# A change to a kernel

A Trainium2 kernel in raw Bass. Each change is traced through the code before it is run; then its result is given, and at the end why.

## The inputs

From the reference program:

~~~python
D_MODEL = 1024
BATCH = 1
SEQ = 1024
DEPTH = 1
DEC_BATCH = 8
DEC_SEQ = 4
PAST_LEN = 1024
PAGE_SIZE = 128
D_MIX = D_MODEL
D_A = D_MIX // 2
A_GROUPS = 8
A_GDIM = D_A // A_GROUPS
CHUNK = 128
D_B = D_MIX - D_A
NSA_HEADS = 8
HEAD_DIM = D_B // NSA_HEADS
NSA_KV_HEADS = 2
HPG = NSA_HEADS // NSA_KV_HEADS
KV_DIM = NSA_KV_HEADS * HEAD_DIM
CMP_LEN = 32
CMP_STRIDE = 16
CMP_HID = 2 * HEAD_DIM
SEL_BLOCK = 64
SEL_TOP = 16
WINDOW = 512
QBLOCK = 128
REL_BUCKETS = 32
REL_MAX_DIST = 128
MEM_LEN = 256
XA_HEADS = 4
XA_HEAD_DIM = D_MODEL // XA_HEADS
D_FF = 2816
CONV_W = 3
D_IN = 2 * D_A + D_B + 6 * KV_DIM + 3 * NSA_HEADS
NORM_EPS = 1e-6
NEG_INF = -1e30
FORCE_BONUS = 1e4
kernel_name = 'nsa_gmlp_hybrid_step'
~~~

## The kernel

This version passes the check below. Parts that the changes do not touch are left out, as marked.

~~~python
import math
from contextlib import ExitStack
import numpy as np
import concourse.bass as bass
from concourse import mybir
F32 = mybir.dt.float32
F32R = mybir.dt.float32r
I32 = mybir.dt.int32
ALU = mybir.AluOpType
ACT = mybir.ActivationFunctionType
AX = mybir.AxisListType
P = 128
D = 1024
KD = D // P
SEQ = 1024
NS, TS = 8, 4
T = SEQ + NS * TS
# ... lines 18 to 20 left out
DA = 512
AG, AGD = 8, 64
H, HKV, HPG, HD = 8, 2, 4, 64
KV = HKV * HD
# ... lines 25 to 37 left out
TMW = 2 * DA + 2 * KV + 3 * H
VECS, VECW = 2048, 768
# ... lines 40 to 46 stand in the diff
O_TMP = O_VT + TILES * 2 * KV
O_CP = O_TMP + 2 * D
TOP = O_CP + 63 + 128 + 504 + 1024 + 1
def rows_of(t):
    return P if t < TILES - 1 else SROWS
class Chain:
    def __init__(self, eng, sem):
        self.eng, self.sem, self.n = eng, sem, 0
    def __call__(self, ins):
        self.n += 1
        ins.then_inc(self.sem, 1)
        self.eng.wait_ge(self.sem, self.n)
PIECES = [(0, FREE3), (FREE3, 2 * FREE3), (2 * FREE3, T)]
class FeatureNorm:
    def __init__(self, nc, K, tag, x, gain, pieces, sq, root, bank, adds=3, chunks=KD):
        S = K.sem
        self.chunks, self.halves = chunks, chunks // 4
        self.nc, self.K, self.x, self.gain, self.pieces, self.sq, self.r, self.bank, self.adds = \
            nc, K, x, gain, pieces, sq, root, bank, adds
        self.squared, self.summed, self.total, self.std = (S(f"{tag}_{n}") for n in ("squares", "sums", "total", "std"))
        self.rstd, self.scaled, self.linked = (S(f"{tag}_{n}") for n in ("rstd", "scaled", "dve"))
    def square(self, act, p, h):
        a, b = self.pieces[p]
        if h == 0 and p >= len(self.sq):
            act.wait_ge(self.total, p + 1 - len(self.sq))
        self.nc.scalar.activation(self.sq[p % len(self.sq)][:, 4 * h:4 * h + 4, 0:b - a], self.x[:, 4 * h:4 * h + 4, a:b],
                                  ACT.Square).then_inc(self.squared, 1)
    def add_up(self, dve, p):
        a, b = self.pieces[p]
        sq = self.sq[p % len(self.sq)]
        dve.wait_ge(self.squared, self.halves * (p + 1))
        for i in range(self.adds):
            w = self.chunks >> (i + 1)
            if i:
                dve.wait_ge(self.linked, (self.adds - 1) * p + i)
            add = self.nc.vector.tensor_tensor(sq[:, 0:w, 0:b - a], sq[:, 0:w, 0:b - a], sq[:, w:2 * w, 0:b - a], ALU.add)
            add.then_inc(self.linked if i + 1 < self.adds else self.summed, 1)
    def spread(self, pe, p):
        a, b = self.pieces[p]
        pe.wait_ge(self.summed if self.adds else self.squared, p + 1 if self.adds else self.halves * (p + 1))
        if p:
            pe.wait_ge(self.std, p)
        n = self.chunks >> self.adds
        for c in range(n):
            last = self.nc.tensor.matmul(self.bank[:, 0:b - a], self.K.ones[:, :], self.sq[p % len(self.sq)][:, c, 0:b - a],
                                         start=c == 0, stop=c == n - 1)
        last.then_inc(self.total, 1)
    def root(self, act, p, free=None):
        a, b = self.pieces[p]
        act.wait_ge(self.total, p + 1)
        if p >= len(self.r):
            act.wait_ge(*(free or (self.scaled, p - 1)))
        self.nc.scalar.activation(self.r[p % len(self.r)][:, 0:b - a], self.bank[:, 0:b - a], ACT.Sqrt, bias=self.K.eps[:, 0:1],
                                  scale=1.0 / (P * self.chunks)).then_inc(self.std, 1)
    def invert(self, dve, p):
        a, b = self.pieces[p]
        r = self.r[p % len(self.r)][:, 0:b - a]
        dve.wait_ge(self.std, p + 1)
        self.nc.vector.reciprocal(r, r).then_inc(self.rstd, 1)
        dve.wait_ge(self.rstd, p + 1)
    def scale(self, dve, p, dst):
# ... lines 108 to 113 left out
def gather(sp, K, half, name, first=0, count=NS // 2):
# ... lines 115 to 128 left out
def gating_operands(K, I):
    tmp = K.top[:, O_TMP:O_TMP + 2 * D]
    cp = K.top[:, O_CP:TOP]
    ws = tmp[:, 2 * DA:].rearrange("p (g t) -> p g t", g=AG)
# ... lines 133 to 137 left out
def mixer_parts(nc):
    WR = TMW - 2 * DA
    with ExitStack() as mem:
        sb = lambda name, shape, side="left": mem.enter_context(nc.sbuf_tensor(name, shape, F32R, side=side))
# ... lines 142 to 145 left out
        low, high = sb("mix_x_low", [P, KD, T], "right"), sb("mix_x_high", [P, KD, T], "right")
# ... lines 147 to 151 left out
    return high, low, wv, wr, early, late
def output_parts(nc):
    with ExitStack() as mem:
        sb = lambda name, shape: mem.enter_context(nc.sbuf_tensor(name, shape, F32R))
        x3_high, x3_low = sb("out_x_high", [P, 4, T]), sb("out_x_low", [P, 4, T])
        sb("out_pad", [P, O_VT - 8 * T])
        w_high, w_low = sb("out_w_high", [P, 2, D]), sb("out_w_low", [P, 2, D])
    return x3_high, x3_low, w_high, w_low
def mixer_inputs(nc, K, I, O):
    S = K.sem
    GROUPS = [(0, 384), (384, 768), (768, T)]
    WR = TMW - 2 * DA
    CHUNKS = 4 + KD
    L = VECS + VECW
    high, low, wv, wr, early, late = K.mix_parts
    rstd = K.big[:, O_HT + 2 * KD * T:O_HT + 2 * KD * T + T]
    x, m, fm, vt = K.x_all, K.top[:, O_M:O_FM], K.top[:, O_FM:O_VT], K.top[:, O_VT:O_TMP]
# ... lines 169 to 172 left out
    sq = [m[:, v_at + 1536:v_at + 1536 + KD * 384].rearrange("p (c n) -> p c n", c=KD)]
    oh, vec = fm[:BUCKETS + 1, 0:L], fm[:H, L:2 * L]
    lng, lnb = tmp[:, 0:DA], tmp[:, DA:2 * DA]
    ws = tmp[:, 2 * DA:].rearrange("p (g t) -> p g t", g=AG)
# ... lines 177 to 192 left out
    f_high, f_low, done, taken, u_made = S("fm_w_high"), S("fm_w_low"), S("fm_product"), S("fm_taken"), S("u_made")
    oh_came, product, rows, stored = S("bias_came"), S("bias_product"), S("bias_rows"), S("bias_dram")
    cuts = [(a, min(a + 512, L)) for a in range(0, L, 512)]
    def landing(i):
# ... lines 197 to 204 left out
    with nc.Block() as block:
        @block.sync
        def _(sp):
            def weights(i):
                if i in (2, 3, 4, 5) or i >= 8:
                    sp.wait_ge(f_low, i - 1)
                sp.dma_start(landing(i), I["w_fm"][i]).then_inc(f_came[i % 2 + (2 if i >= 6 else 0)], 16)
# ... lines 212 to 277 left out
        def _(pe):
# ... lines 279 to 309 left out
            def bias(b):
# ... lines 311 to 366 left out
        def _(act):
# ... lines 368 to 372 left out
            def weights(i):
                act.wait_ge(f_came[i % 2 + (2 if i >= 6 else 0)], 16 * ((i if i < 6 else i - 6) // 2 + 1))
                nc.scalar.activation(part(i, 0), landing(i), ACT.Copy).then_inc(f_high, 1)
# ... lines 376 to 559 left out
    for to, of in [(w2[v], I["w_cmp2"][v]) for v in range(2)] + [(pe_t[v], I["pe_cmp"][v]) for v in range(2)] + \
                  [(b1, I["b_cmp1"]), (b2k, I["b2k"]), (b2v, I["b2v"].to_broadcast([P, P]))]:
        sp.dma_start(to, of).then_inc(K.cmp_came, 16)
def compress_phase(nc, K, I):
    S = K.sem
# ... lines 565 to 572 left out
    first, hidden, second, out, biased = S("cmp_first"), S("cmp_hidden"), S("cmp_second"), S("cmp_out"), S("cmp_bias")
    pe_w1, summed, vch = S("cmp_pe_product"), S("cmp_pe_sums"), S("cmp_dve")
    terms = ar[:, 16384:18432].rearrange("p (q h) -> p q h", h=P)
    c = K.x_tail
    ones, sums = c[:, 168:169], [c[:, 320 + P * v:320 + P * (v + 1)] for v in range(2)]
# ... lines 578 to 708 left out
    for to, of in [(K.big[:, O_HT + 12288:O_HT + 12288 + I["oh_s"].shape[1]], I["oh_s"]), (dq, I["dq"]), (gm, I["gmat"]),
                   (mn, I["mask_new"]), (mw, I["mask_win"]), (ovl[:NCMP], I["overlap"]), (jj, I["jidx"])] + \
                  [(t4[32 * q:32 * q + 32, :], I["rel_bias"]) for q in range(4)]:
        sp.dma_start(to, of).then_inc(K.sample_came, 16)
    for half in range(2):
# ... lines 714 to 716 left out
def sample_attention(nc, K, I):
    S = K.sem
# ... lines 719 to 735 left out
    pready, turned, ptaken, pv, otaken = S("sa_probs"), S("sa_turned"), S("sa_pt"), S("sa_pv"), S("sa_o")
# ... lines 737 to 741 left out
    with nc.Block() as block:
# ... lines 743 to 753 left out
        def _(pe):
# ... lines 755 to 760 left out
            def score(half):
# ... lines 762 to 765 left out
                for kind in range(6):
                    for n in range(4):
                        s = 4 * half + n
                        bank, a, keys = ((2, 64, K.KCS[:, s, :]), (2, 0, K.FM[:, 6, SEQ:T]), (2, 32, K.FM[:, 7, SEQ:T]),
# ... lines 770 to 924 left out
def prompt_attention(nc, K, I):
    S = K.sem
    ar = K.big[:, O_HT:BIG]
    first = K.first_strips
# ... lines 929 to 938 left out
    turned, copied, pv, o_taken = S("pa_turned"), S("pa_turned_taken"), S("pa_pv"), S("pa_o_taken")
# ... lines 940 to 954 left out
    with nc.Block() as block:
# ... lines 956 to 1029 left out
        def _(dve):
            def add(out, scores, bias, least):
# ... lines 1032 to 1039 left out
            def close(n, g):
# ... lines 1041 to 1043 left out
                top = 992 + P * i
# ... lines 1045 to 1077 left out
        def _(act):
# ... lines 1079 to 1097 left out
            def out(n):
                j, i = STEPS[n]
                act.wait_ge(pv, n + 1)
                nc.scalar.activation(K.BT[:, j, i * P:(i + 1) * P], K.bank[7][:, (n % 4) * P:(n % 4 + 1) * P], ACT.Copy).then_inc(o_taken, 1)
# ... lines 1102 to 1110 left out
                    exp(m, 1)
def mix_output(nc, K, I, O, mkt, mv, qx):
    S = K.sem
    M, FM = K.top[:, O_M:O_FM], K.top[:, O_FM:O_VT]
    in_high, in_low = K.mix_parts[0], K.mix_parts[1]
    x3_high, x3_low, w_high, w_low = K.out_parts
    xg = K.memory
    landing = [FM[:, 6336 + D * u:6336 + D * (u + 1)] for u in range(2)]
    ring = [K.mem_first, landing[0], landing[1], K.top[:, O_VT + D:O_VT + 2 * D], K.top[:, O_VT + 3 * D:O_VT + 4 * D]]
    acc = K.top[:, O_VT + 4 * D:O_VT + 4 * D + T]
    x_sq = [FM[:, 4 * T + T * u:4 * T + T * (u + 1)] for u in range(2)]
    spare = K.big[:, O_HT + 2 * KD * T:BIG]
    r_tok = spare[:, 704:712]
    mem_r = K.memory_std
    gated = FeatureNorm(nc, K, "gated", K.U, K.gains[:, 1, 0:4], PIECES,
# ... lines 1126 to 1135 left out
    w_came, w_split, w_made = [S(f"out_w{u}") for u in range(2)], S("out_w_high"), S("out_w_low")
    ht_high, ht_low = S("out_in_high"), S("out_in_low")
    wo_done, added, x_high, x_low = S("wo_product"), S("wo_added"), S("xq_in_high"), S("xq_in_low")
    squared, summed, total, std, inverted = S("xa_squares"), S("xa_sums"), S("xa_total"), S("xa_std"), S("xa_inverted")
    q_done, q_taken = S("xq_product"), S("xq_taken")
    BANKS = [(0, 1, 6), (7, 2, 3)]
# ... lines 1142 to 1152 left out
    with nc.Block() as block:
# ... lines 1154 to 1173 left out
        def _(act):
            def weights(n):
                act.wait_ge(w_came[n % 2], 16 * (n // 2 + 1))
                if n == 1:
                    act.wait_ge(mem_done, 14)
                if n >= 2:
                    freed(act, n - 2)
                nc.scalar.activation(w_high[:, n % 2], landing[n % 2], ACT.Copy).then_inc(w_split, 1)
# ... lines 1182 to 1206 left out
            for j in range(4):
                h, t = j // 2, j % 2
                nc.scalar.activation(mv[:, t, h * 512:(h + 1) * 512], K.bank[2 + j][:, :], ACT.Copy,
                                     scale=r_tok[:, 4 * t:4 * t + 1]).then_inc(mv_taken, 1)
# ... lines 1211 to 1288 left out
        def _(pe):
# ... lines 1290 to 1300 left out
            def terms(n, k, x, high, low):
                a, b = PIECES[x]
                ws = slice(k * P, (k + 1) * P)
                for m, (wt, h) in enumerate(((w_high, high), (w_high, low), (w_low, high))):
                    last = nc.tensor.matmul(K.bank[BANKS[n % 2][x]][:, 0:b - a], wt[:, n % 2, ws], h[:, a:b],
                                            start=k + m == 0, stop=k == KD - 1 and m == 2)
                return last
# ... lines 1308 to 1343 left out
            def spread(p):
                a, b = PIECES[p]
                pe.wait_ge(summed, KD - 1)
                if p == 2:
                    pe.wait_ge(std, 1)
                nc.tensor.matmul(K.bank[4 + p % 2][:, 0:b - a], K.ones[:, :], acc[:, a:b], start=True, stop=True).then_inc(total, 1)
# ... lines 1350 to 1361 left out
            for n in range(KD + 1, N):
                pe.wait_ge(w_made, n + 1)
                for x in range(3):
# ... lines 1365 to 1368 left out
                    if n == KD + 1 and x == 0:
                        spread(2)
class CrossSample:
    def __init__(self, K):
        S = K.sem
# ... lines 1374 to 1382 stand in the diff
        self.tmp = big[:, O_HT + 2 * KD * T:O_HT + 2 * KD * T + 1544]
        assert O_FM + 12288 + 2048 <= TOP
        self.k_came, self.v_came = ([S(f"xs_{x}{n}") for n in range(NS)] for x in "kv")
        self.zeroed, self.q_ready = S("xs_zeroed"), S("xs_q")
    def load_keys(self, sp, I, n):
        sp.dma_start(self.kr[n], I["mem_kt"][n]).then_inc(self.k_came[n], 16)
    def load_values(self, sp, I, n):
        sp.dma_start(self.vr[n], I["mem_v"][n].rearrange("(m p) n -> p m n", p=P)).then_inc(self.v_came[n], 16)
def cross_prompt(nc, K, I, qx, mkt, mv, sample):
    S = K.sem
# ... lines 1393 to 1398 left out
    turned, taken, pv, o_taken, vch = S("xp_turned"), S("xp_turned_taken"), S("xp_pv"), S("xp_o_taken"), S("xp_dve")
    with nc.Block() as block:
# ... lines 1401 to 1407 left out
        def _(pool):
            nc.gpsimd.memset(sample.qbd, 0.0).then_inc(sample.zeroed, 1)
# ... lines 1410 to 1451 left out
        def _(dve):
# ... lines 1453 to 1469 left out
            dve.wait_ge(sample.zeroed, 1)
            for c in range(KD):
                nc.vector.tensor_copy(sample.qbd[:, c, :, 4 * (c // 2):4 * (c // 2) + 4],
                                      qx[:, c, SEQ:T].rearrange("p (n q) -> p n q", n=NS)).then_inc(sample.q_ready, 1)
            for t in range(n):
                for b in range(2):
                    dve.wait_ge(turned, 2 * t + b + 1)
                    if t >= 2:
                        dve.wait_ge(pv, 2 * (t - 1))
# ... lines 1479 to 1485 left out
        def _(act):
# ... lines 1487 to 1495 left out
            def out(t):
                for b in range(2):
                    act.wait_ge(pv, 2 * t + b + 1)
                    nc.scalar.activation(K.HT[:, 4 * b:4 * b + 4, t * P:(t + 1) * P],
                                         K.bank[6 + b][:, :].rearrange("p (c n) -> p c n", c=4), ACT.Copy).then_inc(o_taken, 1)
            exp(0)
            exp(1)
            for t in range(n):
                if t:
                    out(t - 1)
# ... lines 1506 to 1558 stand in the diff
                last.then_inc(o_turned, 1)
# ... lines 1560 to 1565 stand in the diff
                nc.vector.tensor_scalar(st[:, 1:2], st[:, 0:1], -(XHD ** -0.5), None, ALU.mult).then_inc(neg, 1)
                dve.wait_ge(exps, half + 1)
                link(nc.vector.reciprocal(st[:, 3:4], st[:, 2:3]))
# ... lines 1569 to 1576 stand in the diff
                    last = nc.vector.tensor_copy(K.HT[:, c, SEQ + 16 * half:SEQ + 16 * half + 16].rearrange("p (n q) -> p n q", n=4), src)
                link(last)
        @block.scalar
        def _(act):
            for half in range(2):
                act.wait_ge(neg, half + 1)
                if half:
# ... lines 1584 to 1593 stand in the diff
    landing = sb("ff_weights", [P, 2, D])
    sq = sb("ff_squares", [P, KD, FREE3])
    w_high = sb("ff_weights_high", [P, 2, D], F32R)
    w_low = sb("ff_weights_low", [P, 2, D], F32R, side="right")
    a_high, a_low = sb("ff_act_high", [P, SLOTS, T], F32R, side="right"), sb("ff_act_low", [P, SLOTS, T], F32R, side="right")
    d_landing = sb("ff_down", [P, D], side="right")
    d_high, d_low = sb("ff_down_high", [P, 2, D], F32R, side="right"), sb("ff_down_low", [P, 2, D], F32R, side="right")
    ext, ct = sb("ff_row", [P, 1074], side="right")[:, :], sb("ff_conv", [P, T], side="right")[:, :]
    cpt = sb("ff_small", [P, 848], side="right")
    root = [K.x_tail[:, 256:608], K.x_tail[:, 608:960], sb("ff_root", [P, FREE3], side="right")[:, :]]
    prev = cpt[:, 0:FC * 16].rearrange("p (c n) -> p c n", c=FC)
    co = cpt[:, 352:352 + FC * 18].rearrange("p (c n) -> p c n", c=FC)
    cwb = cpt[:, 752:752 + FC * 4].rearrange("p (c n) -> p c n", c=FC)
# ... lines 1607 to 1614 stand in the diff
    conv_done, gelu_done, vch = S("ff_conv_done"), S("ff_gelu"), S("ff_dve")
    act_made, act_split, act_low = S("ff_act"), S("ff_act_high_made"), S("ff_act_low_made")
    d_came, d_split, d_low_made = S("ff_down_came"), S("ff_down_high_made"), S("ff_down_low_made")
    down_done, down_taken = S("ff_down_product"), S("ff_down_taken")
    norm = FeatureNorm(nc, K, "fin", K.XT, K.gains[:, 5, :], ENDS, [sq], root[:2], K.bank[5])
    end_sq, end_sum = S("fin_end_squares"), S("fin_end_sums")
    E = len(ENDS) - 1
    PRODUCTS = 3 * KD
# ... lines 1623 to 1625 left out
    def down_place(c):
        if c >= FC - 2:
            return w_high[:, c % 2, :], w_low[:, c % 2, :]
        return d_high[:, c % 2, :], d_low[:, c % 2, :]
    parts = [(p, c, c + (4 if p < E else 2)) for p in range(E + 1) for c in range(0, KD, 4 if p < E else 2)]
# ... lines 1631 to 1637 stand in the diff
            sp.dma_start(cwb, I["conv_wb"]).then_inc(small, 16)
            sp.dma_start(d_landing[:, :], I["w_down"][0]).then_inc(d_came, 16)
# ... lines 1640 to 1646 stand in the diff
                        if d < FC:
                            sp.wait_ge(d_low_made, d)
                            sp.dma_start(d_landing[:, :], I["w_down"][d]).then_inc(d_came, 16)
            sp.wait_ge(conv_done, FC)
            sp.dma_start(O["conv"], co).then_inc(K.out_sem, 16)
            for n, (p, c, e) in enumerate(parts):
                a, b = ENDS[p]
                sp.wait_ge(norm.scaled, n + 1)
                sp.dma_start(O["y"][:, c:e, a:b], K.XT[:, c:e, a:b]).then_inc(K.out_sem, 16)
            sp.wait_ge(K.out_sem, 16 * K.outs(1 + len(parts)))
# ... lines 1657 to 1663 stand in the diff
                h, l = down_place(c)
                nc.gpsimd.tensor_tensor(l, d_landing[:, :], h, ALU.subtract).then_inc(d_low_made, 1)
            def activation(c):
                pool.wait_ge(act_split, c + 1)
                nc.gpsimd.tensor_tensor(a_low[:, c % SLOTS], ct, a_high[:, c % SLOTS], ALU.subtract).then_inc(act_low, 1)
            weights(0, 0)
# ... lines 1670 to 1681 left out
        def _(pe):
            def products(c, s, x):
                a, b = PIECES[x]
                for k in range(KD):
                    ws = slice(k * P, (k + 1) * P)
                    for n, (wt, h) in enumerate(((w_high, high), (w_high, low), (w_low, high))):
                        last = nc.tensor.matmul(K.bank[3 * s + x][:, 0:b - a], wt[:, s, ws], h[:, k, a:b],
                                                start=k + n == 0, stop=k == KD - 1 and n == 2)
# ... lines 1690 to 1696 stand in the diff
                    last.then_inc(done, 1)
            def down_part(bank, p, o, chunks, first, end):
                a, b = p
                at = slice(o * P, (o + 1) * P)
                for e, c in enumerate(chunks):
# ... lines 1702 to 1706 left out
            def down(g):
                pe.wait_ge(act_low, 2 * g + 2)
                pe.wait_ge(d_low_made, 2 * g + 2)
                for p in range(3):
                    for o in range(KD):
# ... lines 1712 to 1714 left out
                        down_part(K.bank[6 + n % 2], PIECES[p], o, (2 * g, 2 * g + 1), True, True).then_inc(down_done, 1)
            def last_down():
# ... lines 1717 to 1726 left out
                for p in range(len(ENDS)):
                    for o in range(KD):
# ... lines 1729 to 1733 left out
                        if p and o == 3:
                            norm.spread(pe, p - 1)
                pe.wait_ge(norm.std, E)
                pe.wait_ge(end_sum, 2)
                a, b = ENDS[E]
                for n, c in enumerate((0, 4, 5, 6, 7)):
                    if c:
# ... lines 1741 to 1772 stand in the diff
                down(g)
                up_and_gate(2 * g + 3)
            up_and_gate(FC - 2)
            up_and_gate(FC - 1)
            last_down()
# ... lines 1778 to 1799 stand in the diff
                    weights(0, c + 1)
                if c % 2 and c < FC - 1:
# ... lines 1802 to 1810 left out
                act.wait_ge(gate_done, c + 1)
# ... lines 1812 to 1816 left out
                nc.scalar.activation(a_high[:, c % SLOTS], ct, ACT.Copy).then_inc(act_split, 1)
# ... lines 1818 to 1823 left out
            act.wait_ge(norm.total, E)
            for c in range(KD):
                act.wait_ge(down_taken, LAST + KD * E + c + 1)
                nc.scalar.activation(sq[:, c, 0:b - a], K.XT[:, c, a:b], ACT.Square).then_inc(end_sq, 1)
            norm.root(act, E, (norm.scaled, 2 * (E - 1)))
        @block.vector
        def _(dve):
            count = [0]
            def link(ins):
# ... lines 1833 to 1842 stand in the diff
                nc.vector.tensor_copy(es[:, :, 0:2], prev[:, c, :].rearrange("p (n q) -> p n q", q=2))
                dve.wait_ge(up_done, c + 1)
                n = SEQ - 2 * FREE3
                nc.vector.tensor_tensor(ext[:, 2:2 + FREE3], K.bank[0][:, 0:FREE3], root[0], ALU.mult)
                nc.vector.tensor_tensor(ext[:, 2 + FREE3:2 + 2 * FREE3], K.bank[1][:, 0:FREE3], root[1], ALU.mult)
                nc.vector.tensor_tensor(ext[:, 2 + 2 * FREE3:2 + SEQ], K.bank[2][:, 0:n], root[2][:, 0:n], ALU.mult)
                nc.vector.tensor_tensor(es[:, :, 2:6], K.bank[2][:, n:FREE3].rearrange("p (n q) -> p n q", n=NS),
                                        root[2][:, n:FREE3].rearrange("p (n q) -> p n q", n=NS), ALU.mult).then_inc(up_taken, 1)
# ... lines 1851 to 1860 left out
                nc.vector.scalar_tensor_tensor(cs, es[:, :, 2:6], wt[2], cs, ALU.mult, ALU.add).then_inc(conv_done, 1)
            def gate(c):
# ... lines 1863 to 1866 left out
                dve.wait_ge(gate_done, c + 1)
# ... lines 1868 to 1870 left out
            def add(g):
                for p, (a, b) in enumerate(PIECES):
                    for o in range(KD):
                        n = g * TILE + p * KD + o
                        dve.wait_ge(down_done, n + 1)
                        if g and n % TILE == 0:
# ... lines 1877 to 1898 stand in the diff
                conv(c)
                gate(c)
            for g in range(PAIRS - 2):
                conv(2 * g + 2)
                add(g)
# ... lines 1904 to 1918 left out
            for p, (a, b) in enumerate(ENDS):
                for o in range(KD):
                    n = p * KD + o
                    dve.wait_ge(down_done, LAST + n + 1)
                    nc.vector.tensor_tensor(K.XT[:, o, a:b], K.bank[n % 4][:, 0:b - a], K.XT[:, o, a:b], ALU.add).then_inc(down_taken, 1)
# ... lines 1924 to 1927 left out
                    if p == E and o in (5, 6):
# ... lines 1929 to 1933 left out
                        nc.vector.tensor_tensor(sq[:, 0:w, 0:b - a], sq[:, 0:w, 0:b - a], sq[:, w:2 * w, 0:b - a],
                                                ALU.add).then_inc(end_sum, 1)
# ... lines 1936 to 1940 left out
def program(nc, I, O):
    ctx = ExitStack()
    with ctx:
        K = Places()
        K.n_out, K.page_regs = 0, None
        first_part, K.sems = ExitStack(), []
# ... lines 1947 to 1949 left out
        K.sem = phase_sem
        sb = lambda name, shape, dt=F32: ctx.enter_context(nc.sbuf_tensor(name, shape, dt))
        K.ident = sb("ident", [P, P])
        K.ones = sb("ones", [P, P])
        K.gains = sb("gains", [P, 6, KD])
        K.GT = sb("gates_by_token", [P, TILES, 3 * H])
        K.GS = sb("gates_by_head", [P, H, TILES - 1, 3])
        K.stat = sb("stat", [P, 3, 3 * TILES])
        K.eps = sb("eps", [P, 1])
        K.rtok = K.stat[:, 0, 2 * TILES:3 * TILES]
        K.table = sb("table", [BUCKETS + 1, H])
        K.page_table = sb("pages", [1, NS * NPAGE], I32)
        K.n_pool = I["pool_sel"].shape[0]
        x_place, big_place, top_place = ExitStack(), ExitStack(), ExitStack()
        K.mix_parts = mixer_parts(nc)
        K.out_parts = output_parts(nc)
        x = x_place.enter_context(nc.sbuf_tensor("x", [P, TILES * D], F32, side="right"))
        K.big = big_place.enter_context(nc.sbuf_tensor("big", [P, BIG], F32, side="right"))
        K.top = top_place.enter_context(nc.sbuf_tensor("top", [P, TOP], F32))
        K.ps = ctx.enter_context(nc.psum_tensor("ps", [P, 8 * 512], F32))
        K.bank = [K.ps[:, 512 * b:512 * (b + 1)] for b in range(8)]
        K.XT = x[:, 0:KD * T].rearrange("p (c n) -> p c n", c=KD)
        K.HT = K.big[:, O_HT:O_W].rearrange("p (k n) -> p k n", k=KD)
        K.x_all = x
        K.U = K.top[:, O_M:O_M + 4 * T].rearrange("p (c n) -> p c n", c=4)
        K.V = K.top[:, O_M + TILES * DA:O_FM].rearrange("p (t n) -> p t n", t=TILES)
        K.BT = K.top[:, O_M + TILES * DA:O_M + TILES * DA + 4 * T].rearrange("p (c n) -> p c n", c=4)
        K.FM = K.top[:, O_FM:O_VT].rearrange("p (c n) -> p c n", c=8)
        K.VT = K.top[:, O_VT:O_TMP].rearrange("p (t n) -> p t n", t=TILES)
        cp = K.top[:, O_CP:TOP]
        K.KCP, K.VCP = cp[:, 0:63], cp[:, 64:192]
        K.KCS = cp[:, 192:696].rearrange("p (n c) -> p n c", n=NS)
        K.VCS = cp[:, 696:1720].rearrange("p (n c) -> p n c", n=NS)
        K.vec_dram = nc.dram_tensor("bias_rows", [H, VECS + VECW], F32).ap()
        K.gates_dram = nc.dram_tensor("sample_gates", [SROWS, 3 * H], F32).ap()
        K.out_sem, K.gates_sem, K.wtm_sem, K.gating_sem, K.x_came = (
            ctx.enter_context(nc.semaphore(name)) for name in
            ("outputs_written", "gates_in_dram", "token_major_weights", "gating_operands", "x_came_again"))
        K.slots = [a.rearrange("p (v n) -> p v n", v=2) for a in (x[:, 0:8192], K.big[:, O_HT:O_HT + 8192])]
        K.slots_came = [K.sem(f"pages_half{i}") for i in range(2)]
# ... lines 1990 to 1992 left out
        K.sample_small = (e[:, 0:128], e[:, 128:256], e[:, 256:384].rearrange("p (h n) -> p h n", h=2), e[:, 384:401],
                          e[:, 402:406], e[:, 408:416], e[:, 416:422].rearrange("p (h b) -> p h b", h=2), e[:, 424:438])
        K.cmp_small = ([c[:, 64 * v:64 * (v + 1)] for v in range(2)], [c[:, 128 + 16 * v:144 + 16 * v] for v in range(2)],
                       c[:, 160:162], c[:, 162:163], c[:, 192:320], c[:, 164:166])
        K.cmp_came = K.sem("compress_operands")
        K.cmp_w1 = [a.rearrange("p (q h) -> p q h", h=P) for a in (t, K.big[:, O_HT + 10240:O_HT + 12288])]
        K.cmp_w1_came = [K.sem(f"cmp_w{v}_came") for v in range(2)]
        K.sample_came = K.sem("sample_operands")
        K.sample_o = K.big[:, BIG - 256:BIG].rearrange("p (h n) -> p h n", h=2)
        K.memory = K.top[:, O_FM + 4 * T:O_FM + 4 * T + KD * MEM].rearrange("p (c n) -> p c n", c=KD)
        K.memory_std = x[:, KD * T:KD * T + MEM]
        K.mem_first, K.mem_first_came = K.big[:, BIG - D:BIG], ctx.enter_context(nc.semaphore("mem_first_came"))
        K.first_strips = ([x[:, STRS * g:STRS * (g + 1)] for g in range(2)],
                          [x[:, 2 * STRS + STRW * g:2 * STRS + STRW * (g + 1)] for g in range(2)], K.sem("pa_strip0"))
        K.pools = {"cmp": I["pool_cmp"], "sel": I["pool_sel"]}
        K.windows = [(K.V[:, 0:4, :], K.V[:, 4:8, :]),
                     tuple(K.big[:, O_HT + 8192 + 2048 * i:O_HT + 10240 + 2048 * i].rearrange("p (n t) -> p n t", n=4) for i in range(2))]
        K.windows_came = [K.sem(f"windows{i}") for i in range(2)]
# ... lines 2011 to 2037 left out
        mkt = K.top[:, O_FM:O_FM + 2048].rearrange("p (k n) -> p k n", k=KD)
        mv = K.top[:, O_FM + 2048:O_FM + 4096].rearrange("p (t n) -> p t n", t=2)
# ... lines 2040 to 2056 stand in the diff
    exact = BUCKETS // 2
    large = exact + (np.log(np.maximum(n, 1) / exact) / math.log(MAXDIST / exact) * (BUCKETS - exact)).astype(np.int64)
# ... lines 2059 to 2079 left out
    for half in range(2):
# ... lines 2081 to 2096 left out
def kernel(**inputs):
# ... lines 2098 to 2150 left out
    arrays, I, O = {}, {}, {}
# ... lines 2152 to 2154 left out
        I[n] = nc.dram_tensor(f"in_{n}", a.shape, mybir.dt.from_np(a.dtype), kind="ExternalInput").ap()
    for n, s in shapes.items():
        O[n] = nc.dram_tensor(f"out_{n}", s, F32, kind="ExternalOutput").ap()
# ... lines 2158 to 2177 left out
~~~

## The check

Each version is built for the chip and then run in the instruction-level simulator with its race detector on. The run must end, and the outputs must be finite and agree with the reference within bounds. A version can fail by a data race, a semaphore race, a deadlock, NaN or inf, wrong values, a read of memory that it has not written, or a refusal by the build. The simulator fills memory that was never written with NaN and refuses most reads of bytes that still belong to an earlier tile.

## Change 1, to the kernel above

~~~diff
--- before.py
+++ after.py
@@ -40,7 +40,7 @@
 STRS, STRW = 1920, 640
 O_HT = 0
 O_W = O_HT + KD * T
-BIG = O_W + KD * TMW
+BIG = O_W + KD * TMW + 64
 O_M = 0
 O_FM = O_M + TILES * D
 O_VT = O_FM + 8 * T
@@ -1374,9 +1374,9 @@
         top, big = K.top, K.big
         slot = lambda place, o: place[:, o:o + 2048]
         near = [slot(top, o) for o in (4160, 6208, O_FM + 4096, O_FM + 6144, O_FM + 8192, O_FM + 10240)]
-        after = [slot(top, o) for o in (0, 2048, O_FM, O_FM + 2048)] + [slot(big, O_W + 4096), slot(big, O_W + 6144)]
-        keys = near[:4] + after[2:]
-        values = near[4:] + after[:2] + near[:4]
+        after = [slot(top, o) for o in (0, 2048, O_FM, O_FM + 2048)]
+        keys = near[:3] + near[5:] + after[2:] + near[:2]
+        values = near[3:5] + after[:2] + [near[2], near[5]] + after[:2]
         self.kr = [x.rearrange("p (c m) -> p c m", c=KD) for x in keys]
         self.vr = [x.rearrange("p (m n) -> p m n", m=2) for x in values]
         self.qbd = slot(top, O_FM + 12288).rearrange("p (c n r) -> p c n r", c=KD, n=NS)
@@ -1506,53 +1506,63 @@
                 if t + 2 < n:
                     exp(t + 2)
             out(n - 1)
-def cross_sample(nc, K, I, sample, load_weights):
+def cross_sample(nc, K, I, sample, landing, w_came):
     S = K.sem
     kr, vr, qbd, tmp, k_came, v_came = sample.kr, sample.vr, sample.qbd, sample.tmp, sample.k_came, sample.v_came
     px, pt, ox, st = tmp[:, 0:256], tmp[:, 256:512].rearrange("p (m r) -> p m r", m=2), tmp[:, 512:1536], tmp[:, 1536:1544]
     k_used = S("xs_keys_used")
     neg, exps, probs, turned, taken = S("xs_negmax"), S("xs_exp"), S("xs_probs"), S("xs_turned"), S("xs_turned_taken")
     pv, o_taken, o_turned, vch = S("xs_pv"), S("xs_o_taken"), S("xs_o_turned"), S("xs_dve")
+    low, high = K.mix_parts[0], K.mix_parts[1]
+    parted = S("xs_prompt_high")
     with nc.Block() as block:
         @block.sync
         def _(sp):
             for n in range(2, 4):
                 sample.load_values(sp, I, n)
-            for n in range(4, NS):
+            for n in range(4, 6):
                 sample.load_keys(sp, I, n)
-            for n in range(4, NS):
-                sp.wait_ge(k_used, n - 3)
+            for n in range(6, NS):
+                sp.wait_ge(k_used, n - 5)
+                sample.load_keys(sp, I, n)
+            for n in range(4, 6):
+                sp.wait_ge(k_used, n - 1)
                 sample.load_values(sp, I, n)
-            sp.wait_ge(pv, 2)
-            load_weights(sp, 0, 4)
-            sp.wait_ge(k_used, NS)
-            load_weights(sp, 4, KD)
+            for n in range(6, NS):
+                sp.wait_ge(pv, n - 3)
+                sample.load_values(sp, I, n)
+            for c in range(2):
+                sp.dma_start(landing[c], I["w_xo"][c]).then_inc(w_came[c], 16)
         @block.tensor
         def _(pe):
             pe.wait_ge(sample.q_ready, KD)
             for half in range(2):
                 if half:
                     pe.wait_ge(exps, half)
-                for x in range(4):
-                    n = 4 * half + x
-                    pe.wait_ge(k_came[n], 16)
-                    for c in range(KD):
+                for c in range(KD):
+                    for x in range(4):
+                        n = 4 * half + x
+                        if c == 0:
+                            pe.wait_ge(k_came[n], 16)
                         last = nc.tensor.matmul(K.bank[0][32 * x:32 * x + 32, 0:MEM], qbd[:, c, n, :], kr[n][:, c, :],
                                                 start=c == 0, stop=c == KD - 1)
-                    last.then_inc(k_used, 1)
+                        if c == KD - 1:
+                            last.then_inc(k_used, 1)
                 pe.wait_ge(probs, half + 1)
                 for m in range(2):
                     last = nc.tensor.transpose(K.bank[1][:, m * P:(m + 1) * P], px[:, m * P:(m + 1) * P], K.ident[:, :])
                 last.then_inc(turned, 1)
                 pe.wait_ge(taken, half + 1)
-                for x in range(4):
-                    n = 4 * half + x
-                    pe.wait_ge(v_came[n], 16)
-                    for b in range(2):
-                        for m in range(2):
+                for b in range(2):
+                    for m in range(2):
+                        for x in range(4):
+                            n = 4 * half + x
+                            if b + m == 0:
+                                pe.wait_ge(v_came[n], 16)
                             last = nc.tensor.matmul(K.bank[2 + b][32 * x:32 * x + 32, :], pt[:, m, 32 * x:32 * x + 32],
                                                     vr[n][:, m, b * 512:(b + 1) * 512], start=m == 0, stop=m == 1)
-                    last.then_inc(pv, 1)
+                            if b + m == 2:
+                                last.then_inc(pv, 1)
                 pe.wait_ge(o_taken, half + 1)
                 for c in range(KD):
                     last = nc.tensor.transpose(K.bank[4 + c // 4][:, (c % 4) * P:(c % 4 + 1) * P], ox[:, c * P:(c + 1) * P], K.ident[:, :])
@@ -1560,6 +1570,10 @@
         @block.vector
         def _(dve):
             link = Chain(dve, vch)
+            def lows(first, last):
+                for c in range(first, last):
+                    dve.wait_ge(parted, c + 1)
+                    nc.vector.tensor_tensor(low[:, c, 0:SEQ], K.HT[:, c, 0:SEQ], high[:, c, 0:SEQ], ALU.subtract)
             for half in range(2):
                 dve.wait_ge(k_used, 4 * half + 4)
                 link(nc.vector.tensor_reduce(st[:, 0:1], K.bank[0][:, 0:MEM], AX.X, ALU.max))
@@ -1569,8 +1583,10 @@
                 nc.vector.tensor_scalar(px, px, st[:, 3:4], None, ALU.mult).then_inc(probs, 1)
                 dve.wait_ge(turned, half + 1)
                 nc.vector.tensor_copy(pt, K.bank[1][:, 0:2 * P].rearrange("p (m r) -> p m r", m=2)).then_inc(taken, 1)
+                lows(4 * half, 4 * half + 3)
                 dve.wait_ge(pv, 4 * half + 4)
                 nc.vector.tensor_copy(ox, K.ps[:, 1024:2048]).then_inc(o_taken, 1)
+                lows(4 * half + 3, 4 * half + 4)
                 dve.wait_ge(o_turned, half + 1)
                 for c in range(KD):
                     src = K.bank[4 + c // 4][:, (c % 4) * P:(c % 4 + 1) * P].rearrange("p (n r) -> p n r", n=4)[:, :, 4 * (c // 2):4 * (c // 2) + 4]
@@ -1584,10 +1600,12 @@
                     act.wait_ge(turned, half)
                 nc.scalar.activation(px, K.bank[0][:, 0:MEM], ACT.Exp, bias=st[:, 1:2], scale=XHD ** -0.5,
                                      accum_out=st[:, 2:3]).then_inc(exps, 1)
+                for c in range(4 * half, 4 * half + 4):
+                    nc.scalar.activation(high[:, c, 0:SEQ], K.HT[:, c, 0:SEQ], ACT.Copy).then_inc(parted, 1)
 SLOTS = 4
 PAIRS = FC // 2
 ENDS = [(x, x + T // 4) for x in range(0, T, T // 4)]
-def cross_output_and_ffn(nc, K, I, O, w, w_came, mem):
+def cross_output_and_ffn(nc, K, I, O, came, mem):
     S = K.sem
     sb = lambda name, shape, dt=F32, **side: mem.enter_context(nc.sbuf_tensor(name, shape, dt, **side))
     high, low = sb("ff_in_high", [P, KD, T], F32R), sb("ff_in_low", [P, KD, T], F32R)
@@ -1607,8 +1625,13 @@
     es = ext[:, 1026:1074].rearrange("p (n q) -> p n q", n=NS)
     cs = ct[:, SEQ:T].rearrange("p (n q) -> p n q", n=NS)
     xo_done, added, high_made, low_made = S("xo_product"), S("xo_added"), S("xo_high"), S("xo_low")
-    xnorm = FeatureNorm(nc, K, "ffn", K.XT, K.gains[:, 4, :], PIECES, [sq], root, K.bank[5])
-    came = [S(f"ff_{s}_came") for s in ("up", "gate")]
+    xo_high, xo_low = K.mix_parts[1], K.mix_parts[0]
+    flat = sq.rearrange("p c n -> p (c n)")
+    acc, x_sq = flat[:, 0:T], flat[:, T:2 * T]
+    sample_high, sample_low = S("xo_sample_high"), S("xo_sample_low")
+    squared, summed, total, std, inverted = S("ffn_squares"), S("ffn_sums"), S("ffn_total"), S("ffn_std"), S("ffn_inverted")
+    XB = KD // 2
+    BANKS = [(0, 1, 2), (5, 6, 7)]
     w_split, low_done = ([S(f"ff_{s}_{x}") for s in ("up", "gate")] for x in ("high", "low"))
     small, zeroed = S("ff_small_came"), S("ff_zeroed")
     up_done, gate_done, up_taken = S("ff_up"), S("ff_gate"), S("ff_up_taken")
@@ -1631,7 +1654,11 @@
     with nc.Block() as block:
         @block.sync
         def _(sp):
+            for n in range(2, KD):
+                sp.wait_ge(low_done[n % 2], n // 2)
+                sp.dma_start(landing[:, n % 2], I["w_xo"][n]).then_inc(came[n % 2], 16)
             for x, name in enumerate(("w_up", "w_gate")):
+                sp.wait_ge(low_done[x], XB)
                 sp.dma_start(landing[:, x], I[name][0]).then_inc(came[x], 16)
             sp.wait_ge(xo_done, PRODUCTS)
             sp.dma_start(prev, I["conv_prev"]).then_inc(small, 16)
@@ -1640,7 +1667,7 @@
             for c in range(1, FC + 1):
                 for x, name in enumerate(("w_up", "w_gate")):
                     if c < FC:
-                        sp.wait_ge(low_done[x], c)
+                        sp.wait_ge(low_done[x], XB + c)
                         sp.dma_start(landing[:, x], I[name][c]).then_inc(came[x], 16)
                     if c % 2 == 0:
                         d = c - 1 + x
@@ -1657,7 +1684,7 @@
         @block.gpsimd
         def _(pool):
             def weights(s, c):
-                pool.wait_ge(w_split[s], c + 1)
+                pool.wait_ge(w_split[s], XB + c + 1)
                 nc.gpsimd.tensor_tensor(w_low[:, s], landing[:, s], w_high[:, s], ALU.subtract).then_inc(low_done[s], 1)
             def down(c):
                 pool.wait_ge(d_split, c + 1)
@@ -1690,7 +1717,7 @@
                 return last
             def up_and_gate(c):
                 for s, (done, taken) in enumerate(((up_done, up_taken), (gate_done, act_made))):
-                    pe.wait_ge(low_done[s], c + 1)
+                    pe.wait_ge(low_done[s], XB + c + 1)
                     pe.wait_ge(taken, c)
                     for x in range(3):
                         last = products(c, s, x)
@@ -1741,32 +1768,44 @@
                         pe.wait_ge(end_sq, c + 1)
                     last = nc.tensor.matmul(K.bank[5][:, 0:b - a], K.ones[:, :], sq[:, c, 0:b - a], start=n == 0, stop=n == 4)
                 last.then_inc(norm.total, 1)
-            for p, (a, b) in enumerate(PIECES):
-                for c in range(KD):
-                    n = KD * p + c
-                    if p == 0:
-                        pe.wait_ge(w_came[c], 16)
-                    if n >= 4:
-                        pe.wait_ge(added, n - 3)
+            def terms(bank, slot, x, k, high, low):
+                a, b = PIECES[x]
+                ws = slice(k * P, (k + 1) * P)
+                for m, (wt, h) in enumerate(((w_high, high), (w_high, low), (w_low, high))):
+                    last = nc.tensor.matmul(K.bank[bank][:, 0:b - a], wt[:, slot, ws], h[:, k, a:b],
+                                            start=k + m == 0, stop=k == KD - 1 and m == 2)
+                return last
+            def spread(p, bank):
+                a, b = PIECES[p]
+                nc.tensor.matmul(K.bank[bank][:, 0:b - a], K.ones[:, :], acc[:, a:b], start=True, stop=True).then_inc(total, 1)
+            for n in range(KD):
+                pe.wait_ge(low_done[n % 2], n // 2 + 1)
+                for x in range(3):
+                    if n == 0 and x == 2:
+                        pe.wait_ge(sample_low, 1)
+                    if n >= 2:
+                        pe.wait_ge(added, 3 * (n - 2) + x + 1)
                     for k in range(KD):
-                        last = nc.tensor.matmul(K.bank[(6, 7, 1, 4)[n % 4]][:, 0:b - a], w[:, c, k, :], K.HT[:, k, a:b],
-                                                start=k == 0, stop=k == KD - 1)
+                        last = terms(BANKS[n % 2][x], n % 2, x, k, xo_high, xo_low)
                     last.then_inc(xo_done, 1)
-                    if p and c == 3:
-                        xnorm.spread(pe, p - 1)
-            for s in range(2):
-                pe.wait_ge(low_done[s], 1)
+            pe.wait_ge(low_done[0], XB + 1)
+            pe.wait_ge(added, 3 * (KD - 1))
+            for k in range(KD):
+                pe.wait_ge(low_made, k + 1)
+                for x in range(3):
+                    last = terms(x, 0, x, k, high, low)
+            last.then_inc(up_done, 1)
+            pe.wait_ge(added, PRODUCTS)
+            pe.wait_ge(summed, KD - 1)
+            spread(0, 6)
+            spread(1, 7)
+            pe.wait_ge(low_done[1], XB + 1)
             for x in range(3):
-                pe.wait_ge(low_made, KD * (x + 1))
-                for s, done in enumerate((up_done, gate_done)):
-                    if s == 1 and x == 2:
-                        pe.wait_ge(xnorm.std, 3)
-                    last = products(0, s, x)
-                    if x == 2:
-                        last.then_inc(done, 1)
+                last = products(0, 1, x)
                 if x == 0:
-                    pe.wait_ge(added, PRODUCTS)
-                    xnorm.spread(pe, 2)
+                    pe.wait_ge(std, 1)
+                    spread(2, 6)
+            last.then_inc(gate_done, 1)
             up_and_gate(1)
             for g in range(PAIRS - 2):
                 up_and_gate(2 * g + 2)
@@ -1778,22 +1817,32 @@
         @block.scalar
         def _(act):
             def weights(s, c):
-                act.wait_ge(came[s], 16 * c + 16)
+                act.wait_ge(came[s], 16 * (XB + c) + 16)
                 nc.scalar.activation(w_high[:, s], landing[:, s], ACT.Copy).then_inc(w_split[s], 1)
             def down(c):
                 act.wait_ge(d_came, 16 * c + 16)
                 nc.scalar.activation(down_place(c)[0], d_landing[:, :], ACT.Copy).then_inc(d_split, 1)
+            def xo_weights(n):
+                act.wait_ge(came[n % 2], 16 * (n // 2 + 1))
+                nc.scalar.activation(w_high[:, n % 2], landing[:, n % 2], ACT.Copy).then_inc(w_split[n % 2], 1)
+            xo_weights(0)
+            nc.scalar.activation(xo_high[:, :, SEQ:T], K.HT[:, :, SEQ:T], ACT.Copy).then_inc(sample_high, 1)
+            xo_weights(1)
+            for c in range(KD):
+                act.wait_ge(xo_done, 3 * (c + 1))
+                if c + 2 < KD:
+                    xo_weights(c + 2)
+                else:
+                    weights(c % 2, 0)
+                act.wait_ge(added, 3 * (c + 1))
+                if c > 1:
+                    act.wait_ge(summed, c - 1)
+                nc.scalar.activation(x_sq if c else acc, K.XT[:, c, :], ACT.Square).then_inc(squared, 1)
+                nc.scalar.activation(high[:, c, :], K.XT[:, c, :], ACT.Copy, scale=K.gains[:, 4, c:c + 1]).then_inc(high_made, 1)
             for p, (a, b) in enumerate(PIECES):
-                for c in range(KD):
-                    act.wait_ge(added, KD * p + c + 1)
-                    nc.scalar.activation(high[:, c, a:b], K.XT[:, c, a:b], ACT.Copy, scale=K.gains[:, 4, c:c + 1]).then_inc(high_made, 1)
-                    if c == 5:
-                        xnorm.square(act, p, 0)
-                xnorm.square(act, p, 1)
-                xnorm.root(act, p)
-                if p == 0:
-                    weights(0, 0)
-                    weights(1, 0)
+                act.wait_ge(total, p + 1)
+                nc.scalar.activation(root[p][:, 0:b - a], K.bank[(6, 7, 6)[p]][:, 0:b - a], ACT.Sqrt, bias=K.eps[:, 0:1],
+                                     scale=1.0 / D).then_inc(std, 1)
             for c in range(FC):
                 act.wait_ge(up_done, c + 1)
                 if c + 1 < FC:
@@ -1833,10 +1882,12 @@
                 count[0] += 1
                 ins.then_inc(vch, 1)
                 dve.wait_ge(vch, count[0])
-            def low_part(n):
-                (a, b), c = PIECES[n // KD], n % KD
-                dve.wait_ge(high_made, n + 1)
-                nc.vector.scalar_tensor_tensor(low[:, c, a:b], K.XT[:, c, a:b], K.gains[:, 4, c:c + 1], high[:, c, a:b],
+            def xo_weights(n):
+                dve.wait_ge(w_split[n % 2], n // 2 + 1)
+                nc.vector.tensor_tensor(w_low[:, n % 2], landing[:, n % 2], w_high[:, n % 2], ALU.subtract).then_inc(low_done[n % 2], 1)
+            def low_part(c):
+                dve.wait_ge(high_made, c + 1)
+                nc.vector.scalar_tensor_tensor(low[:, c, :], K.XT[:, c, :], K.gains[:, 4, c:c + 1], high[:, c, :],
                                                ALU.mult, ALU.subtract).then_inc(low_made, 1)
             def conv(c):
                 wt = [cwb[:, c, x:x + 1] for x in range(4)]
@@ -1877,22 +1928,26 @@
                             dve.wait_ge(down_taken, n)
                         nc.vector.tensor_tensor(K.XT[:, o, a:b], K.bank[6 + n % 2][:, 0:b - a], K.XT[:, o, a:b],
                                                 ALU.add).then_inc(down_taken, 1)
+            xo_weights(0)
+            dve.wait_ge(sample_high, 1)
+            nc.vector.tensor_tensor(xo_low[:, :, SEQ:T], K.HT[:, :, SEQ:T], xo_high[:, :, SEQ:T], ALU.subtract).then_inc(sample_low, 1)
+            xo_weights(1)
+            for c in range(KD):
+                for x, (a, b) in enumerate(PIECES):
+                    dve.wait_ge(xo_done, 3 * c + x + 1)
+                    nc.vector.tensor_tensor(K.XT[:, c, a:b], K.bank[BANKS[c % 2][x]][:, 0:b - a], K.XT[:, c, a:b], ALU.add).then_inc(added, 1)
+                if c + 2 < KD:
+                    xo_weights(c + 2)
+                if c:
+                    dve.wait_ge(squared, c + 1)
+                    if c > 1:
+                        dve.wait_ge(summed, c - 1)
+                    nc.vector.tensor_tensor(acc, acc, x_sq, ALU.add).then_inc(summed, 1)
+                low_part(c)
             for p, (a, b) in enumerate(PIECES):
-                for c in range(KD):
-                    n = KD * p + c
-                    dve.wait_ge(xo_done, n + 1)
-                    nc.vector.tensor_tensor(K.XT[:, c, a:b], K.bank[(6, 7, 1, 4)[n % 4]][:, 0:b - a], K.XT[:, c, a:b],
-                                            ALU.add).then_inc(added, 1)
-                    if n >= 2:
-                        low_part(n - 2)
-                    if p and c == 1:
-                        xnorm.add_up(dve, p - 1)
-                    if p and c == 5:
-                        xnorm.invert(dve, p - 1)
-            low_part(PRODUCTS - 2)
-            low_part(PRODUCTS - 1)
-            xnorm.add_up(dve, 2)
-            xnorm.invert(dve, 2)
+                dve.wait_ge(std, p + 1)
+                nc.vector.reciprocal(root[p][:, 0:b - a], root[p][:, 0:b - a]).then_inc(inverted, 1)
+            dve.wait_ge(inverted, 3)
             dve.wait_ge(small, 32)
             dve.wait_ge(zeroed, 1)
             for c in range(2):
@@ -2040,17 +2095,14 @@
         qx = K.big[:, O_W:O_W + KD * T].rearrange("p (c n) -> p c n", c=KD)
         mix_output(nc, K, I, O, mkt, mv, qx)
         sample = CrossSample(K)
-        xo = K.big[:, O_W:O_W + KD * D].rearrange("p (c k n) -> p c k n", c=KD, k=KD)
-        xo_came = [K.sem(f"xo_w{c}") for c in range(KD)]
-        def load_xo(sp, first, last):
-            for c in range(first, last):
-                sp.dma_start(xo[:, c], I["w_xo"][c]).then_inc(xo_came[c], 16)
+        landing = [K.top[:, 2 * KD * T + D * c:2 * KD * T + D * (c + 1)] for c in range(2)]
+        w_came = [K.sem(f"ff_{x}_came") for x in ("up", "gate")]
         cross_prompt(nc, K, I, qx, mkt, mv, sample)
-        cross_sample(nc, K, I, sample, load_xo)
+        cross_sample(nc, K, I, sample, landing, w_came)
         top_place.close()
         big_place.close()
         with ExitStack() as mem:
-            cross_output_and_ffn(nc, K, I, O, xo, xo_came, mem)
+            cross_output_and_ffn(nc, K, I, O, w_came, mem)
         x_place.close()
 def bucket(dist):
     n = np.maximum(dist, 0)
~~~

### Trace

1. Hunks in order.
- `BIG` grows by 64 floats.
- `CrossSample` re-deals the key and value slots, all in `K.top`.
- `cross_sample` has new load gates, loops interleaved over samples in banks 0, 2 and 3, and a high/low split of `K.HT` into `K.mix_parts`. It loads two `w_xo` chunks into `landing`.
- The FFN phase runs the xo product as three F32R terms in banks 0-2 and 5-7. Its norm is rebuilt on `acc`/`x_sq`, the semaphores `came`, `w_split` and `low_done` are offset by `XB`=4, and sums go to banks 6, 7, 6.
- `program` drops `xo` and creates `w_came`.

2. Layout. T=1056 and KD*T=8448. With nine tiles, O_FM=9216, O_VT=17664, O_TMP=19968, O_CP=22016 and TOP=23736. BIG = 8448+10432+64 = 18944. The named right-side tensors `mix_x_low` then `mix_x_high` descend, and `rstd` starts at 16896, so mix_parts[0] is big[0:8448] (the HT place) and mix_parts[1] is big[8448:16896]. The padding lines 142 to 145 are left out, so whether they follow `BIG` is not visible.

3. Does it fit? top+big+x = 23736+18944+9216 = 51896 floats. The visible persistent tensors add about 866, giving 52762*4 = 211048 B against about 212,800. FFN phase, left: 16896+2048+2816+2048 = 23808. Right: x 9216, then 2048+8448+1024+4096+1074+1056+848+352 = 18946. With the 866 that is 52836*4 = 211344 B. About 1.5 KB remains, enough for small padding.

4. What do the FFN right tensors overlay? `w_low` takes 2048 floats: big[16896:18944], exactly above mix_parts[1]. That explains the 64. `a_high`/`a_low` cover mix_parts[1]. `d_landing`, `d_high`, `d_low`, `ext`, `ct`, `cpt` and root[2] cover HT. The DMAs into `prev`, `cwb` and `d_landing` follow `sp.wait_ge(xo_done, PRODUCTS)`, and `xo_done` still ends at 24. root[2] is written after total 3, which follows `added` 24. The `zeroed` memset lies in left-out pool lines. It had to protect the same HT bytes before, and the 24 count it could use keeps its meaning.

5. Slots. kr0..7 start at 4160, 6208, 13312, 19456, 9216, 11264, 4160, 6208. vr0..7 start at 15360, 17408, 0, 2048, 13312, 19456, 0, 2048. Key 6 waits k_used 1 (kr0 free) and key 7 waits 2. Value 4 waits 3 (kr2) and value 5 waits 4 (kr3). Value 6 waits pv 3 (vr2) and value 7 waits pv 4 (vr3). Landing is top[16896:18944] and overlaps vr0 and vr1; it is issued after pv 4. The first six loads sit in the same six `near` slots, though their gates in `cross_prompt` are left out. No cycle: pv 1..4 need only values 0..3, issued first.

6. Interleaved matmul groups: four open groups share bank 0, then bank 2+b. Does one `start` clear another's bits? Each output is `32 * x:32 * x + 32`, one quadrant. The Trainium skill's PSUM page says the clear covers bank × written quadrants, so the groups are independent. The same page lets different column tiles share a bank. `if b + m == 2` is true only at b=m=1, the last read. Matmuls complete in order, so k_used and pv count samples properly.

7. Split in `cross_sample`. ACT writes `high[:, c, 0:SEQ]` in big[8448:16896]. Former contents were qx, whose readers sit in the previous block. `tmp` begins at 16896, disjoint. DVE waits parted c+1, then writes HT − high in place over HT. ACT has finished reading chunk c by then. Half 0: parted 1..3, then 4; half 1: 5..7, then 8. ACT issues these after its exp and waits on nothing of DVE's between, so no cycle. The sample columns, written by DVE in this block, are other bytes.

8. Sample columns in the FFN. ACT copies HT[SEQ:T] to xo_high, DVE waits `sample_high` and subtracts in place, and PE waits `sample_low` at n=0, x=2. PIECES[2] is 704..1056, the only one with those columns.

9. Weight ring. Chunks 0 and 1 bring came to 16 each. Chunk 2 is loaded after low_done[0]≥1, and ACT waits 32. Chunk 7: low_done[1]≥3, ACT waits 64. w_up[0]: low_done[0]≥4, and ACT waits 16*4+16=80, the fifth load. w_up[1]: low_done≥5, ACT waits 96. w_high slot reuse follows `xo_done` 3(c+1). Increments of `low_done` pass from DVE to pool only after w_split 5, itself after DVE's fourth, so they are ordered. FFN `landing` sits at left offset 16896, the preloaded address.

10. PE banks. n=2 waits added 1,2,3; n=7 waits 16,17,18. Up product in banks 0-2: added 21 means n=6 is drained. Gate in 3-5, after added 24. Sums: bank 6 and bank 7 after added 24 and summed 7; bank 6 again after std 1. Summed reaches exactly 7 (c=1..7).

11. `acc`/`x_sq`. ACT c=2 waits summed 1 before overwriting x_sq, and c=7 waits 6. DVE waits squared c+1 and summed c-1. low_part waits high_made c+1. ACT at c needs added 3(c+1), issued by DVE before it waits for ACT; DVE's xo_weights(c+2) needs the ACT copy placed before that wait. No cycle. The reciprocals wait std and then `inverted` 3 before conv reads the roots. `sq` is reused by `norm` only after ACT has passed total 3.

12. Operand forms. `w_xo[c]` formerly went to `xo[:, c]` ([P, 8, 128]) and now goes to [P, 1024]. The flat order is equal, but the host shape is left out, so one of the two versions has unequal ranks. The old one built, which does not settle the new one. `sq.rearrange` acts on a tensor handle, a form shown as usable on tensors. F32R outputs come from ACT and DVE writes, as matmul operands need.

13. Weighing. No race, cycle or count error appears. The riskiest access is the preload into vr0/vr1, closed by the `pv` ≥ 4 wait. What remains is the build: the DMA shape, the hidden padding and the tight space. The forecast is a pass.

Verdict before the run: it passes the check (chance of passing: 80 in 100).

### Result

The version read memory that it had not written, or went out of bounds.

~~~text
RuntimeError: Attempt to read data for sbuf tensor ff_weights (id: 36) accessed memory that's potentially conflicting with
  - top (line 2023, 
~~~

## Trying a fix

The message, cut after `top (line 2023,`, refuses a read through `ff_weights` (id 36) because its bytes still belong to `top`; 2023 is `top`'s line. `cross_sample` loads `I["w_xo"][0]` and `[1]` through `K.top[:, 2 * KD * T + D * c:...]`, floats 16896 to 18944. In the next phase `high` and `low` take 2 * 8448 = 16896 floats, so `landing`, that is `ff_weights`, starts on those bytes. Both `xo_weights` helpers, on ACT and DVE, read it for n = 0 and 1 before any DMA has written through `ff_weights`. Equal addresses do not hand over ownership. The change set this off with the preload and these two reads. A repair can read chunks 0 and 1 through the `top` views that received them. Moving their DMAs into the last phase would also do, but would drop the early load.

~~~diff
--- before.py
+++ after.py
@@ -1606,5 +1606,5 @@
 PAIRS = FC // 2
 ENDS = [(x, x + T // 4) for x in range(0, T, T // 4)]
-def cross_output_and_ffn(nc, K, I, O, came, mem):
+def cross_output_and_ffn(nc, K, I, O, preloaded, came, mem):
     S = K.sem
     sb = lambda name, shape, dt=F32, **side: mem.enter_context(nc.sbuf_tensor(name, shape, dt, **side))
@@ -1627,4 +1627,5 @@
     xo_done, added, high_made, low_made = S("xo_product"), S("xo_added"), S("xo_high"), S("xo_low")
     xo_high, xo_low = K.mix_parts[1], K.mix_parts[0]
+    xo_landing = preloaded + [landing[:, n % 2] for n in range(2, KD)]
     flat = sq.rearrange("p c n -> p (c n)")
     acc, x_sq = flat[:, 0:T], flat[:, T:2 * T]
@@ -1825,5 +1826,5 @@
             def xo_weights(n):
                 act.wait_ge(came[n % 2], 16 * (n // 2 + 1))
-                nc.scalar.activation(w_high[:, n % 2], landing[:, n % 2], ACT.Copy).then_inc(w_split[n % 2], 1)
+                nc.scalar.activation(w_high[:, n % 2], xo_landing[n], ACT.Copy).then_inc(w_split[n % 2], 1)
             xo_weights(0)
             nc.scalar.activation(xo_high[:, :, SEQ:T], K.HT[:, :, SEQ:T], ACT.Copy).then_inc(sample_high, 1)
@@ -1885,5 +1886,5 @@
             def xo_weights(n):
                 dve.wait_ge(w_split[n % 2], n // 2 + 1)
-                nc.vector.tensor_tensor(w_low[:, n % 2], landing[:, n % 2], w_high[:, n % 2], ALU.subtract).then_inc(low_done[n % 2], 1)
+                nc.vector.tensor_tensor(w_low[:, n % 2], xo_landing[n], w_high[:, n % 2], ALU.subtract).then_inc(low_done[n % 2], 1)
             def low_part(c):
                 dve.wait_ge(high_made, c + 1)
@@ -2103,5 +2104,5 @@
         big_place.close()
         with ExitStack() as mem:
-            cross_output_and_ffn(nc, K, I, O, w_came, mem)
+            cross_output_and_ffn(nc, K, I, O, landing, w_came, mem)
         x_place.close()
 def bucket(dist):
~~~

Chunks 0 and 1 are now read through the tensor that wrote them; chunks 2 to 7 and the later up and gate weights are written and read through `ff_weights`. The passing version already read `K.HT` after `big_place.close()`, so a read of closed `top` should be accepted. No space or semaphore count changes, and chunk 2 still waits for `low_done`. The remaining risk is a later fault in the rebuilt norm, the split parts or left-out lines, which the first stop hid. Chance of passing: 82 in 100.

The patched version passed the check.

The run confirms that reading chunks 0 and 1 through `top` satisfies the check; the patched version was not run on a chip. Addresses, data and order are unchanged, so the patch only quiets the ownership check, and it gives up nothing. "before any DMA has written through `ff_weights`" is too wide: chunk 2 waits only for `low_done[0]` at 1 and may land before chunk 1 is read, but in the other slot.

## Why change 1 failed

The deciding rule is the check's stated one: it refuses most reads of bytes that still belong to an earlier tile, here a read through another tensor name than the writer used. Before the change, `xo` was loaded and read as `K.big`, and `landing` only took DMAs issued through `ff_weights`, so writer and reader shared a name.

On a chip the address holds the loaded weights and the `came` waits cover the DMA, so the printed code suggests only the checker objects; the chip was not run.

The trace in hindsight. Step 9 gives the right address in "FFN `landing` sits at left offset 16896, the preloaded address." It went wrong in what it took from that: it treated equal addresses as enough and never asked under which name the bytes were written, though `K.top[...]` and `sb("ff_weights", ...)` were both printed. The code also showed the accepted habit: `mixer_parts` and `output_parts` make named tensors early, and the phases read what they wrote through those same names. Step 7's in-place split does this with `K.mix_parts`, partly reading `K.HT`, written and read as `big`.

Step 13 named the preload into vr0/vr1 as riskiest but closed it only on the `pv` wait, which settles order. Its "What remains is the build" was therefore false: the ownership of the preloaded bytes was still open. Step 12 left the DMA shape open; both `landing[c]` and `landing[:, n % 2]` take `I["w_xo"][n]` with a [P, D] destination, and the patched version passed with them, so that form builds. Step 6's interleaved groups stand unchanged in the patched version.

To carry over. When data is preloaded across a close and a new allocation at the same address, check that the reader uses the tensor name the writer used; a matching offset and a completed semaphore wait do not satisfy this simulator's ownership rule.
